# A change to a kernel

A Trainium2 kernel in raw Bass. Each change is traced through the code before it is run; then its result is given, and at the end why.

## The inputs

From the reference program:

~~~python
D_MODEL = 1024
BATCH = 1
SEQ = 256
DEPTH = 2
HEAD_DIM = 64
FOX_HEADS = 4
NSA_HEADS = 6
NSA_KV_HEADS = 2
DSA_HEADS = 6
MIX_WIDTH = (FOX_HEADS + NSA_HEADS + DSA_HEADS) * HEAD_DIM
ROPE_THETA = 10000.0
Q_BLOCK = 128
NSA_Q_BLOCK = 64
CMP_LEN = 32
CMP_STRIDE = 16
CMP_HIDDEN = 2 * HEAD_DIM
SEL_BLOCK = 64
SEL_TOPN = 16
WINDOW = 512
IDX_HEADS = 4
IDX_DIM = 64
DSA_TOPK = 256
N_EXPERTS = 64
N_GROUPS = 8
TOPK_GROUPS = 4
MOE_TOPK = 8
EXPERT_DIM = 256
SHARED_DIM = 256
ROUTED_SCALE = 2.5
MOE_BLOCK = 256
ALPHA = (2 * DEPTH) ** 0.25
BETA = (8 * DEPTH) ** -0.25
LN_EPS = 1e-5
NEG = -1e30
FORCE = 1e6
N_IN = sum(width for _, width in SEGMENTS)
kernel_name = 'hybrid_fox_nsa_dsa_moe_deepnorm'
_drawn_inputs = setup_inputs
def setup_inputs(seed: int = 0) -> dict:
    key = jax.random.key(seed)
    ks = jax.random.split(key, 24)
    def nrm(k, shape, scale):
        return jax.random.normal(k, shape, jnp.float32) * scale
    L = DEPTH
    return {
        'x': nrm(ks[0], (BATCH, SEQ, D_MODEL), 1.0),
        'w_in': nrm(ks[1], (L, D_MODEL, N_IN), D_MODEL ** -0.5),
        'fox_forget_bias': 3.0 + nrm(ks[2], (L, FOX_HEADS), 0.5),
        'cmp_pos_k': nrm(ks[3], (L, CMP_LEN, HEAD_DIM), 0.1),
        'cmp_w1_k': nrm(ks[4], (L, CMP_LEN * HEAD_DIM, CMP_HIDDEN), (CMP_LEN * HEAD_DIM) ** -0.5),
        'cmp_w2_k': nrm(ks[5], (L, CMP_HIDDEN, HEAD_DIM), CMP_HIDDEN ** -0.5),
        'cmp_pos_v': nrm(ks[6], (L, CMP_LEN, HEAD_DIM), 0.1),
        'cmp_w1_v': nrm(ks[7], (L, CMP_LEN * HEAD_DIM, CMP_HIDDEN), (CMP_LEN * HEAD_DIM) ** -0.5),
        'cmp_w2_v': nrm(ks[8], (L, CMP_HIDDEN, HEAD_DIM), CMP_HIDDEN ** -0.5),
        'w_out': nrm(ks[9], (L, MIX_WIDTH, D_MODEL), MIX_WIDTH ** -0.5 * BETA),
        'ln1_g': 1.0 + nrm(ks[10], (L, D_MODEL), 0.01),
        'ln1_b': nrm(ks[11], (L, D_MODEL), 0.01),
        'w_router': nrm(ks[12], (L, D_MODEL, N_EXPERTS), D_MODEL ** -0.5),
        'b_router': nrm(ks[13], (L, N_EXPERTS), 0.01),
        'w_gate': nrm(ks[14], (L, N_EXPERTS, D_MODEL, EXPERT_DIM), D_MODEL ** -0.5),
        'w_up': nrm(ks[15], (L, N_EXPERTS, D_MODEL, EXPERT_DIM), D_MODEL ** -0.5),
        'w_down': nrm(ks[16], (L, N_EXPERTS, EXPERT_DIM, D_MODEL), EXPERT_DIM ** -0.5 * BETA),
        'ws_gate': nrm(ks[17], (L, D_MODEL, SHARED_DIM), D_MODEL ** -0.5),
        'ws_up': nrm(ks[18], (L, D_MODEL, SHARED_DIM), D_MODEL ** -0.5),
        'ws_down': nrm(ks[19], (L, SHARED_DIM, D_MODEL), SHARED_DIM ** -0.5 * BETA),
        'ln2_g': 1.0 + nrm(ks[20], (L, D_MODEL), 0.01),
        'ln2_b': nrm(ks[21], (L, D_MODEL), 0.01),
    }
def setup_inputs(seed=0):
    import zlib
    import numpy as np
    out = dict(_drawn_inputs(seed))
    spreads = {}
    factors = {'cmp_pos_k': 4.265}
    for name, (base, spread) in spreads.items():
        noise = np.random.default_rng([zlib.crc32(name.encode()), seed]).standard_normal(out[name].shape)
        drawn = base * np.exp(spread * noise) if base else spread * noise
        out[name] = jnp.asarray(drawn.astype(out[name].dtype))
    for name, factor in factors.items():
        out[name] = (out[name] * factor).astype(out[name].dtype)
    return out
~~~

## The kernel

This version passes the check below. Parts that the changes do not touch are left out, as marked.

~~~python
import numpy as np
import concourse.bass as bass
from concourse import mybir
from contextlib import ExitStack
F32 = mybir.dt.float32
F32R = mybir.dt.float32r
BF16 = mybir.dt.bfloat16
I32 = mybir.dt.int32
ALU = mybir.AluOpType
ACT = mybir.ActivationFunctionType
AX = mybir.AxisListType.X
P = 128
DEPTH, D, T = 2, 1024, 256
TT = T // P
KD = D // P
HD = 64
# ... lines 17 to 23 left out
STREAM = [("in", c) for c in range(7)] + [("cmp", 0), ("cmp", 1)] + [("in", c) for c in range(7, 11)] + [("out", n) for n in range(4)]
SPLIT_IN = [n for n, (what, c) in enumerate(STREAM) if what == "in" and c >= 2]
SPLIT_OUT = [n for n, (what, c) in enumerate(STREAM) if what == "out"]
SPLIT = SPLIT_IN + SPLIT_OUT
# ... lines 28 to 34 left out
NE, EF = 64, 256
# ... lines 36 to 38 left out
SLOTS = 64
ROUNDS = T // SLOTS
EW = KD * 2 * EF + (EF // P) * D
EGU = KD * 2 * EF
# ... lines 43 to 68 left out
        self.eng, self.sem, self.n = eng, sem, 0
# ... lines 70 to 72 left out
    def link(self, ins):
        self.mark(ins)
        self.eng.wait_ge(self.sem, self.n)
# ... lines 76 to 82 left out
def build(nc, x, pieces, rows, small, moe_w, ws, router, lnw, consts, out, dbg=None):
    ctx = ExitStack()
    with ctx:
        at = [(nc.sbuf_base + 63) // 64 * 64]
        def place(name, shape, dt=F32, where=None):
            size = int(np.prod(shape[1:])) * (2 if dt == BF16 else 4)
            size = (size + 31) // 32 * 32
            start = at[0] if where is None else where[0]
            t = nc.alloc_sbuf_tensor_at(name, shape, dt, offset=start)
            if where is None:
# ... lines 93 to 96 left out
        ex = [place(f"expert_weights{s}", [P, 2, EW]) for s in range(2)]
        sp_at = [at[0] - 8 * EW]
# ... lines 99 to 112 left out
        assert at[0] - shared_at == EW * 4
# ... lines 114 to 146 left out
        misc_c = place("misc_c", [P, TT * 16 + TT + SLOTS + 4])
        cvis = misc_c[:, 0:TT * 16].rearrange("p (t c) -> p t c", t=TT)
        anyvis = misc_c[:, TT * 16:TT * 16 + TT]
        iota1 = misc_c[:, TT * 16 + TT:TT * 16 + TT + SLOTS]
        row_mix = misc_c[:, TT * 16 + TT + SLOTS:]
# ... lines 152 to 154 left out
        wsh = place("shared_weights", [P, EW], where=[shared_at])
# ... lines 156 to 159 left out
        xs = [place(f"x_part{j}", [P, TT, D], BF16, where=moe_at) for j in range(3)]
# ... lines 161 to 163 left out
        rest = place("x_rest", [P, TT, D], F32, where=[moe_at[0] - 8 * D])
        hot = [place(f"hot{s}", [P, TT, P], BF16, where=moe_at) for s in range(2)]
        hotT = [place(f"hotT{s}", [P, T], F32R, where=moe_at) for s in range(2)]
        h_sb = place("h_sb", [P, EF], F32, where=moe_at)
        hT = place("hT", [P, EF // P, P], F32, where=moe_at)
        sig = place("sig", [P, EF], F32, where=moe_at)
        assert moe_at[0] <= ring_end
        gw2 = place("gate_weights", [P, TT, NE, 3], BF16, where=ra)
        gwr = place("gate_rest", [P, NE], F32, where=ra)
        gslot = place("gate_slot", [P, 2], F32, where=ra)
        flag = place("overflow", [1, 1], I32, where=ra)
        rsm = place("route_small", [P, 24], F32, where=ra)
        assert ra[0] <= route_at + 4 * 2 * CPAIRS * CROWS + 4 * PIECE, ra[0] - route_at
        sh_at = [ln_at + 4 * (2 * D + 5 * TT * NE)]
        shT = place("shared_hT", [P, 2, T], F32, where=sh_at)
        shS = place("shared_sig", [P, 2, T], F32, where=sh_at)
        assert sh_at[0] <= route_at
        bank = [ctx.enter_context(nc.psum_tensor(f"bank{b}", [P, 512], F32))[:, :] for b in range(8)]
        names = []
        def sem(name):
            s = ctx.enter_context(nc.semaphore(name))
            names.append(s)
            return s
        once = ctx.enter_context(nc.semaphore("constants_loaded"))
# ... lines 188 to 194 stand in the diff
        proj = sem("projected")
        out_dve, out_act = sem("projection_rotated"), sem("projection_copied")
        hq_dve, hq_act = sem("rotated_heads"), sem("plain_heads")
        turned, turned_out = sem("heads_transposed"), sem("heads_in_sbuf")
        dots, dots_out = sem("index_dots"), sem("index_relu")
        dots_free = sem("index_relu_used")
        dmask_ready = sem("dsa_mask_ready")
        misc_rd, gate_exp, gates_ready = sem("misc_ready"), sem("gate_exp"), sem("gates_ready")
        fabs, fln, lf_ready, cum, c_ready = sem("fox_abs"), sem("fox_ln"), sem("fox_log_forget"), sem("fox_cumsum"), sem("fox_rows_ready")
        blk_ready, hid, gelu_u, gelu_e, gelu_ready = sem("cmp_blocks"), sem("cmp_hidden"), sem("gelu_arg"), sem("gelu_exp"), sem("gelu_ready")
        kv_ps, kv_sb = sem("cmp_kv"), sem("cmp_kv_sb")
        sc_ps, sc_sub, sc_exp, pc_ready = sem("cmp_scores"), sem("cmp_shifted"), sem("cmp_exp"), sem("cmp_probs")
        s_ready, m_ready, e_ready, p_ready = sem("scores"), sem("row_max"), sem("exps"), sem("probs")
        pt_ps, pt_sb, pv, o_sb = sem("probs_turned"), sem("probsT_ready"), sem("values_added"), sem("heads_out")
        mix = sem("mixed")
        ln_var, ln_rs, ln_half = sem("ln_variance"), sem("ln_rstd0"), sem("ln_half_normalised")
        ln_done, ln_done_pool = sem("ln_done_by_vector"), sem("ln_done_by_gpsimd")
        pad_ready, hg_ps, hg_sb = sem("block_padding_zero"), sem("gelu_turned"), sem("geluT_ready")
        split_a, split_rest, split_b, split_c = sem("x_part0_ready"), sem("x_rest_ready"), sem("x_part1_ready"), sem("x_part2_ready")
        logits, lg_exp, sel_ready, ranks, routed_ready = sem("router_logits"), sem("router_exp"), sem("selected"), sem("ranks"), sem("routes_ready")
        sh_ps, sh_exp, sh_gate = sem("shared_gate_up"), sem("shared_sigmoid"), sem("shared_silu")
        sh_up, sh_h = sem("shared_up_sb"), sem("shared_h")
        dve_own, act_own, pool_own = sem("vector_order"), sem("scalar_order"), sem("pool_order")
        class Sweep:
            def __init__(self, tag):
                self.hot, self.gat, self.xg, self.hotT = sem(tag + "hot_ready"), sem(tag + "gathered"), sem(tag + "gathered_sb"), sem(tag + "hotT_ready")
                self.gu, self.ex, self.h = sem(tag + "gate_up"), sem(tag + "sigmoid"), sem(tag + "h_ready")
                self.ht_ps, self.ht = sem(tag + "h_transposed"), sem(tag + "hT_ready")
                self.dn, self.yh, self.yl, self.sc = sem(tag + "down"), sem(tag + "y_hi_ready"), sem(tag + "y_lo_ready"), sem(tag + "added_back")
        main, over = Sweep("main_"), Sweep("over_")
# ... lines 225 to 234 left out
        def parts_ready(eng, n):
            if n in LO_VECTOR:
                eng.wait_ge(lo_dve, LO_VECTOR.index(n) + 1)
            else:
                eng.wait_ge(lo_pool, LO_POOL.index(n) + 1)
        def hi_free(eng, n):
            q = SPLIT.index(n)
# ... lines 242 to 247 left out
        def hi_of(n):
            return piece_hi[SPLIT.index(n) % HI_RING]
# ... lines 250 to 253 left out
        def proj_out(c):
            if c in ROPE_PIECES:
                return out_dve, 2 * ROPE_PIECES.index(c) + 1
            if c in (4, 5):
                return hq_ready(c)
            return out_act, 2 * [2, 3, 6].index(c) + 1
        def hq_ready(c):
            if c in ROPE_PIECES:
                return hq_dve, 2 * ROPE_PIECES.index(c) + 1
            return hq_act, 2 * [3, 4, 5].index(c) + 1
# ... lines 264 to 272 left out
        def copy_xT(act, turned_, ready, first, t, banks):
            for g in range(2):
                act.wait_ge(turned_, first + 2 * t + g + 1)
                act.copy(xT[:, 4 * g:4 * g + 4, t * P:(t + 1) * P], banks[g].rearrange("p (k c) -> p k c", k=4)).then_inc(ready, 1)
        with nc.Block() as block:
            @block.sync
            def _(sp):
                for dst, src in ((x_sb[:, :, :], x.rearrange("b (t p) d -> p (b t) d", p=P)),
                                 (ident[:, :], consts["ident"])):
                    sp.dma_start(dst, src).then_inc(x_ld, 16)
                sp.dma_start(piece[0][:, :, :], pieces[DEPTH - 1, 0].rearrange("p (k c) -> p k c", k=KD)).then_inc(early_piece, 16)
                for dst, src in ((cmask_f[:, :], consts["cmask"]),
# ... lines 285 to 287 left out
                    sp.dma_start(dst, src).then_inc(once, 16)
                sp.wait_ge(early_piece, 16)
                sp.wait_ge(once, 16 * 5)
# ... lines 291 to 294 left out
                    turn_x(pe, early_ps, t, (bank[4 + 2 * t], bank[5 + 2 * t]))
            @block.scalar
            def _(act):
                for t in range(TT):
                    copy_xT(act, early_ps, early_sb, 0, t, (bank[4 + 2 * t], bank[5 + 2 * t]))
            @block.vector
            def _(dve):
                dve.wait_ge(x_ld, 32)
                dve.wait_ge(once, 16 * 5)
                nc.vector.tensor_copy(identb[:, :], ident[:, :])
                for a in range(2):
                    nc.vector.tensor_copy(cmask[:, a, :], cmask_f[:, :])
        with nc.Fori(0, DEPTH) as layer:
            def of(t):
                return t[bass.ds(layer, 1)]
            with nc.Block() as block:
                @block.sync
                def _(sp):
                    def load_piece(n):
                        if n >= RING:
                            what, m = STREAM[n - RING]
                            if what == "in":
                                sp.wait_ge(proj, 2 * m + 2)
                            else:
                                sp.wait_ge(hid, 1)
# ... lines 320 to 326 stand in the diff
                        load_piece(n)
                    sp.dma_start(smalls[:, :], of(small).rearrange("l p c -> p (l c)")).then_inc(small_ld, 16)
# ... lines 329 to 355 stand in the diff
                        with sp.Fori(0, ROUNDS - 1) as r:
                            with sp.Fori(0, PAIRS) as n:
                                sp.wait_ge(over.sc, r * PAIRS + n + 1)
                                sp.dma_start(ex[0][:, :, :], of(moe_w)[0, bass.ds(n * 2, 2)].rearrange("e p c -> p e c")).then_inc(over_ld, 16)
                        sp.wait_ge(over.sc, (ROUNDS - 1) * PAIRS + 1)
                    with sp.Else():
                        sp.nop()
                    sp.dma_start(piece[0][:, :, :], of(pieces)[0, 0].rearrange("p (k c) -> p k c", k=KD)).then_inc(piece_ahead, 16)
                    sp.wait_ge(piece_ahead, 16)
                @block.tensor
                def _(pe):
                    def three_products(out_, n, t, ks):
                        cols = slice(t * P, (t + 1) * P)
                        hi, lo = hi_of(n), piece_lo[n % RING]
                        for k in ks:
                            pe.matmul(out_, x_hi[:, k, cols], hi[:, k, :], start=(k == 0), stop=False)
                            pe.matmul(out_, x_hi[:, k, cols], lo[:, k, :], start=False, stop=False)
                            mm = pe.matmul(out_, x_lo[:, k, cols], hi[:, k, :], start=False, stop=(k == KD - 1))
                        return mm
                    def project(c, between=None):
                        n = STREAM.index(("in", c))
                        if n in SPLIT:
                            parts_ready(pe, n)
                            pe.wait_ge(xlo_ready, 2)
                        elif n > 0:
                            pe.wait_ge(piece_ld[n % RING], piece_count(n))
                        for t in range(TT):
# ... lines 383 to 385 left out
                            if n in SPLIT:
                                for k in range(KD):
                                    if between is not None and t == 0:
# ... lines 389 to 396 left out
                    def turn_heads(c):
                        for t in range(TT):
                            j = turns.index((c, t))
# ... lines 400 to 428 left out
                    def cmp_hidden():
                        pe.wait_ge(c_ready, 2)
                        for kv in range(2):
                            n = STREAM.index(("cmp", kv))
# ... lines 433 to 435 left out
                        for i in range(CPAIRS):
                            for kv in range(2):
                                n = STREAM.index(("cmp", kv))
# ... lines 439 to 453 left out
                    def cmp_scores(j):
                        if j == 0:
                            pe.wait_ge(kv_sb, 2)
                            pe.wait_ge(turned_out, 2 * TURNED.index(8) + 2)
# ... lines 458 to 463 left out
                    def scores(u):
# ... lines 465 to 468 left out
                        if u < 2:
                            pe.wait_ge(out_dve, 2 * ROPE_PIECES.index(9 + u) + 2)
                            pe.wait_ge(turned_out, 2 * TURNED.index(5) + 2)
# ... lines 472 to 509 left out
                    def add_values(v):
                        what, u = TURNS[v]
                        pe.wait_ge(pt_sb, v + 1)
                        if what == "unit":
                            kind, o, i = UNITS[u]
                            first, last = kind != "win", kind not in ("slc", "win")
                            if first and o >= 2:
# ... lines 517 to 520 left out
                            for h in range(2):
                                pe.matmul(ob[h * HD:(h + 1) * HD, 0:T], vbuf[:, 0, values(kind, h, i)], probT[v % 2][:, h, 0:T], start=first, stop=False, skip_group_check=True)
# ... lines 523 to 566 left out
                    for t in range(TT):
                        for n in range(N_OUT_PIECES):
                            m = STREAM.index(("out", n))
# ... lines 570 to 594 left out
                    for t in range(TT):
                        route(t)
                        for f in range(2):
                            mm = shared_gate_up(f, t, bank[6][:, (f * TT + t) * P:(f * TT + t + 1) * P])
                    mm.then_inc(sh_ps, 1)
                    for t in range(TT):
                        mm = shared_gate_up(2, t, bank[0][:, t * P:(t + 1) * P])
                    mm.then_inc(sh_ps, 1)
                    pe.wait_ge(sel_ready, 1)
                    sel0, sel1 = rt[:, 2, 0, :], rt[:, 2, 1, :]
                    pe.matmul(bank[4][:, 0:NE], upper[:, 0, 0:P], sel0, start=True, stop=True)
                    pe.matmul(bank[4][:, NE:2 * NE], upper[:, 0, P:T], sel0, start=True, stop=False)
                    pe.matmul(bank[4][:, NE:2 * NE], upper[:, 1, P:T], sel1, start=False, stop=True)
                    pe.matmul(bank[4][0:1, 2 * NE:3 * NE], ones[:, 0:1], sel0, start=True, stop=False)
                    pe.matmul(bank[4][0:1, 2 * NE:3 * NE], ones[:, 0:1], sel1, start=False, stop=True).then_inc(ranks, 1)
                    A, B, C, R = bank[4], bank[5], bank[6], bank[7]
                    R_hot = R[:, 0:P].bitcast(BF16)
                    def shared_down(t, c):
                        pe.wait_ge(sh_h, 1)
                        for f in range(2):
                            pe.matmul(bank[2 * t + c][:, :], shT[:, f, t * P:(t + 1) * P], wsh[:, EGU + f * D + c * 512:EGU + f * D + (c + 1) * 512],
                                      start=False, stop=False, skip_group_check=True)
                    def shared_part(n):
                        if n < TT:
# ... lines 619 to 643 stand in the diff
                            mm = pe.transpose(R[:, T + f * P:T + (f + 1) * P], h_sb[:, f * P:(f + 1) * P], ident[:, :])
                        mm.then_inc(sw.ht_ps, 1)
                    def down(sw, W, k):
                        pe.wait_ge(sw.ht, k)
                        for c in range(2):
                            for f in range(2):
                                for e in range(2):
                                    mm = pe.matmul((A, B)[c][e * SLOTS:(e + 1) * SLOTS, :], hT[:, f, e * SLOTS:(e + 1) * SLOTS],
                                                   W[:, e, EGU + f * D + c * 512:EGU + f * D + (c + 1) * 512], start=(f == 0), stop=(f == 1))
                        mm.then_inc(sw.dn, 1)
                    def add_back(sw, par, k, last=False, opens=False):
                        pe.wait_ge(sw.yl, k)
                        pe.wait_ge(sw.hotT, k)
                        for t in range(TT):
                            for c in range(2):
                                for y in (y_hi, y_lo):
                                    mm = pe.matmul(bank[2 * t + c][:, :], hotT[par][:, t * P:(t + 1) * P], y[:, c * 512:(c + 1) * 512],
                                                   start=(opens and y is y_hi), stop=False, skip_group_check=True)
                            if last:
                                mm.then_inc(combined, 1)
# ... lines 664 to 673 stand in the diff
                            pe.wait_ge(main.hotT, n + 1)
                            gather(main, 1 - s, n + 1, n + 2)
                        if last:
                            add_back(main, 1 - s, n)
                        turn_h(main, n + 1)
                        if early:
                            shared_part(n)
                        if not first and not last:
                            add_back(main, 1 - s, n, opens=early and n == 1)
                        pe.wait_ge(dn_ld[s], 16 * i + 16)
                        if not last:
                            pe.wait_ge(main.xg, 2 * (n + 2))
# ... lines 686 to 693 stand in the diff
                    with pe.Fori(early_pairs // 2, PAIRS // 2 - 1) as i:
                        step(1, 2 * i + 1, i)
                        step(0, 2 * i + 2, i + 1)
                    step(1, PAIRS - 1, PAIRS // 2 - 1, last=True)
                    add_back(main, 1, PAIRS, last=True)
                    more = pe.value_load(flag[0:1, 0:1], min_val=0, max_val=1)
                    with pe.If(more > 0):
                        pe.nop().then_inc(over.sc, 1)
                        with pe.Fori(0, ROUNDS - 1) as r:
                            with pe.Fori(0, PAIRS) as n:
                                k = r * PAIRS + n + 1
                                gather(over, 0, n, k)
                                pe.wait_ge(over_ld, 16 * k)
                                gate_up(over, 0, ex[0], k)
                                turn_h(over, k)
                                down(over, ex[0], k)
                                add_back(over, 0, k)
                    with pe.Else():
                        pe.nop()
                    for t in range(TT):
                        normalised(pe, 1, t)
                        turn_x(pe, xt_ps, t, (bank[4 + 2 * t], bank[5 + 2 * t]))
                @block.scalar
                def _(act):
# ... lines 718 to 734 left out
                    def read_turned(c):
                        for t in range(TT):
                            j = 2 * TURNED.index(c) + t
# ... lines 738 to 756 left out
                            act.nop().then_inc(turned_out, 1)
# ... lines 758 to 815 left out
                    def exps(u):
# ... lines 817 to 825 left out
                        act.nop().then_inc(e_ready, 1)
# ... lines 827 to 837 left out
                    for v, (what, u) in enumerate(TURNS):
# ... lines 839 to 849 left out
                        act.nop().then_inc(pt_sb, 1)
                        if v >= 1:
                            heads_out(v - 1)
                    heads_out(len(TURNS) - 1)
                    def deviation(first, t):
                        act.wait_ge(ln_var, first + t + 1)
                        act.activation(ln_s[:, t, 16:17], ln_s[:, t, 15:16], ACT.Sqrt).then_inc(ln_rs, 1)
                    def split_x(t):
                        act.copy(xs[0][:, t, :], x_sb[:, t, :]).then_inc(split_a, 1)
                    def router_out(t):
                        act.wait_ge(logits, t + 1)
                        act.activation(rt[:, 0, t, :], bank[5][:, t * NE:(t + 1) * NE], ACT.Sigmoid).then_inc(lg_exp, 1)
                    deviation(0, 0)
                    copy_xT(act, xt_ps, xt_sb, 0, 0, (bank[4], bank[5]))
                    deviation(0, 1)
                    act.wait_ge(mix, TT)
                    split_x(0)
                    router_out(0)
                    copy_xT(act, xt_ps, xt_sb, 0, 1, (bank[2], bank[3]))
                    router_out(1)
                    split_x(1)
                    for t in range(TT):
                        act.wait_ge(split_rest, t + 1)
                        act.copy(xs[1][:, t, :], rest[:, t, :]).then_inc(split_b, 1)
                    act.wait_ge(sh_ps, 1)
                    act.activation(shS[:, :, :].rearrange("p f c -> p (f c)"), bank[6], ACT.Sigmoid).then_inc(sh_exp, 1)
                    act.wait_ge(sh_ps, 2)
# ... lines 877 to 883 stand in the diff
                        act.copy(xgT[par][:, 0:4, :], A[:, :].rearrange("p (k c) -> p k c", k=4)).then_inc(sw.xg, 1)
                    def y_high(sw, par, k):
                        act.wait_ge(sw.dn, k)
                        act.wait_ge(sw.hotT, k)
                        for c in range(2):
                            act.activation(y_hi[:, c * 512:(c + 1) * 512], (A, B)[c][:, :], ACT.Copy, scale=gslot[:, par:par + 1]).then_inc(sw.yh, 1)
                    def step(s, n, last=False, early=False):
                        sigmoid(main, n + 1)
                        if not last:
                            read_gathered(main, 1 - s, n + 2)
                        if early and n < TT:
                            act.wait_ge(sh_ps, 3 + n)
                            act.copy(shT[:, 1, n * P:(n + 1) * P], C[:, 0:P]).then_inc(sh_up, 1)
                        y_high(main, s, n + 1)
                    read_gathered(main, 0, 1)
                    for n in range(3):
                        step(n % 2, n, early=True)
                    with act.Fori(1, PAIRS // 2 - 1) as i:
                        step(1, 2 * i + 1)
                        step(0, 2 * i + 2)
                    step(1, PAIRS - 1, last=True)
                    more = act.value_load(flag[0:1, 0:1], min_val=0, max_val=1)
                    with act.If(more > 0):
                        with act.Fori(0, ROUNDS - 1) as r:
# ... lines 908 to 912 left out
                    with act.Else():
                        act.nop()
# ... lines 915 to 919 left out
                def _(pool):
# ... lines 921 to 923 left out
                    def split_lo(n):
                        if n in SPLIT_OUT:
# ... lines 926 to 928 left out
                        else:
                            pool.wait_ge(hi_ready, SPLIT.index(n) + 1)
# ... lines 931 to 939 left out
                    def scale_half(first):
                        for t in range(TT):
                            pool.wait_ge(ln_half, first + t + 1)
                            pool.wait_ge(ln_ld, 16 * (2 if first else 1))
# ... lines 944 to 948 left out
                    for t in range(TT):
                        pool.wait_ge(split_a, t + 1)
                        G.tensor_tensor(rest[:, t, :], x_sb[:, t, :], xs[0][:, t, :], ALU.subtract).then_inc(split_rest, 1)
                    for t in range(TT):
                        pool.wait_ge(split_b, t + 1)
                        G.tensor_tensor(xs[2][:, t, :], rest[:, t, :], xs[1][:, t, :], ALU.subtract).then_inc(split_c, 1)
# ... lines 955 to 959 left out
                def _(dve):
                    own = Order(dve, dve_own)
                    V = nc.vector
                    def rotate(c):
                        for t in range(TT):
                            j = 2 * TURNED.index(c) + t
                            slot = (2 * c + t) % 4
                            dve.wait_ge(proj, 2 * c + t + 1)
                            if c >= 7:
                                prev = {7: 5, 8: 4, 9: 7, 10: 8}[c]
                                dve.wait_ge(turned, 2 * TURNED.index(prev) + t + 1)
# ... lines 971 to 979 left out
                            dve.nop().then_inc(out_dve, 1)
                            own.link(V.tensor_tensor(hq[:, slot, :], hq[:, slot, :], rope_tmp[:, :], ALU.add))
                            dve.nop().then_inc(hq_dve, 1)
# ... lines 983 to 997 left out
                    def index_sum(i):
                        for h in range(2):
# ... lines 1000 to 1008 left out
                            dve.nop().then_inc(dots_free, 1)
                    def index_top():
# ... lines 1011 to 1018 left out
                        own.link(V.tensor_scalar(score[:, :], score[:, :], -2.0e38, NEG, ALU.is_gt, ALU.mult))
# ... lines 1020 to 1023 left out
                    def blocks(kv):
# ... lines 1025 to 1032 left out
                        dve.nop().then_inc(blk_ready, 1)
                    def split_lo(n):
                        dve.wait_ge(hi_ready, SPLIT.index(n) + 1)
# ... lines 1036 to 1060 left out
                    def normalise(u):
# ... lines 1062 to 1073 left out
                        dve.nop().then_inc(p_ready, 1)
# ... lines 1075 to 1078 left out
                    c1 = float(np.sqrt(2 / np.pi))
# ... lines 1080 to 1103 left out
                    dve.nop().then_inc(sc_sub, 1)
                    rotate(10)
                    def cmp_norm():
# ... lines 1107 to 1115 left out
                        dve.nop().then_inc(pc_ready, 1)
# ... lines 1117 to 1127 left out
                    def norm(first, ready, counts):
                        for t in range(TT):
                            if ready is not None:
# ... lines 1131 to 1138 left out
                            dve.wait_ge(ln_rs, first + t + 1)
# ... lines 1140 to 1147 left out
                            if cut:
                                xx = x_sb[:, t, 0:cut]
                                own.link(V.tensor_scalar(xx, xx, ln_s[:, t, 12:13], r, ALU.subtract, ALU.mult))
                                dve.wait_ge(ln_ld, 16 * (2 if first else 1))
# ... lines 1152 to 1155 left out
                    for t in range(TT):
                        dve.wait_ge(lg_exp, t + 1)
                        own.link(V.tensor_tensor(sb[:, t, :], sg[:, t, :], biases[:, FOX:FOX + NE], ALU.add))
                        grp, tk, gm = rsm[:, 0:8], rsm[:, 8:16], rsm[:, 16:24]
                        for g in range(NGRP):
                            own.mark(V.max(gw[:, t, g * 8:(g + 1) * 8], sb[:, t, g * 8:(g + 1) * 8]))
                        own.settle()
                        best = gw[:, t, :].rearrange("p (g c) -> p g c", g=NGRP)
                        own.link(V.tensor_reduce(grp, best[:, :, 0:2], AX, ALU.add))
                        own.link(V.max(tk, grp))
                        own.link(V.tensor_scalar(gm, grp, tk[:, 3:4], None, ALU.is_gt))
                        own.link(V.tensor_scalar(rk[:, t, 0:8], grp, tk[:, 3:4], None, ALU.is_equal))
                        own.link(V.tensor_reduce(rk[:, t, 24:25], gm, AX, ALU.add))
                        own.link(V.tensor_tensor_scan(rk[:, t, 8:16], ones[:, 0:8], rk[:, t, 0:8], rk[:, t, 24:25], ALU.mult, ALU.add))
                        own.link(V.tensor_scalar(rk[:, t, 8:16], rk[:, t, 8:16], 4.0, None, ALU.is_le))
                        own.link(V.tensor_tensor(rk[:, t, 0:8], rk[:, t, 0:8], rk[:, t, 8:16], ALU.mult))
                        own.link(V.tensor_tensor(gm, gm, rk[:, t, 0:8], ALU.max))
                        own.link(V.tensor_scalar(rk[:, t, 16:24], gm, -NEG, NEG, ALU.mult, ALU.add))
                        sbg = sb[:, t, :].rearrange("p (g c) -> p g c", g=NGRP)
                        gmb = gm.unsqueeze(2).broadcast_to([P, NGRP, 8])
                        own.link(V.tensor_tensor(sbg, sbg, gmb, ALU.mult))
                        own.link(V.tensor_tensor(sbg, sbg, rk[:, t, 16:24].unsqueeze(2).broadcast_to([P, NGRP, 8]), ALU.add))
                        own.link(V.max(tk, sb[:, t, :]))
                        own.link(V.match_replace(sb[:, t, :], tk, sb[:, t, :], TAKEN))
                        own.link(V.tensor_scalar(sl[:, t, :], sb[:, t, :], -2.0e38, None, ALU.is_le))
                    own.link(V.tensor_tensor(gw, sg, sl, ALU.mult))
# ... lines 1182 to 1198 stand in the diff
                        for t in range(TT):
                            for e in range(2):
                                ins = V.tensor_scalar(hot[par][:, t, e * SLOTS:(e + 1) * SLOTS], iota1,
                                                      rk[:, t, bass.ds(n * 2 + e, 1)], sl[:, t, bass.ds(n * 2 + e, 1)], ALU.is_equal, ALU.mult)
                                own.mark(ins)
                        own.settle()
                        dve.nop().then_inc(sw.hot, 1)
                    def read_gathered(sw, par, k):
                        dve.wait_ge(sw.gat, k)
                        V.tensor_copy(xgT[par][:, 4:8, :], B[:, :].rearrange("p (k c) -> p k c", k=4)).then_inc(sw.xg, 1)
                    def read_hotT(sw, par):
                        own.mark(V.tensor_copy(hotT[par][:, :], R_hot))
                        for e in range(2):
                            rows_ = slice(e * SLOTS, (e + 1) * SLOTS)
                            own.mark(V.tensor_reduce(gslot[rows_, par:par + 1], R[rows_, P + 3 * e:P + 3 * e + 3], AX, ALU.add))
                        own.settle()
                        dve.nop().then_inc(sw.hotT, 1)
                    def silu(sw, k):
                        dve.wait_ge(sw.ex, k)
                        own.link(V.tensor_tensor(sig[:, :], sig[:, :], C[:, 0:EF], ALU.mult))
                        V.tensor_tensor(h_sb[:, :], sig[:, :], C[:, EF:2 * EF], ALU.mult).then_inc(sw.h, 1)
                    def read_hT(sw, k):
                        dve.wait_ge(sw.ht_ps, k)
                        V.tensor_copy(hT[:, :, :].rearrange("p f c -> p (f c)"), R[:, T:T + EF]).then_inc(sw.ht, 1)
                    def y_low(sw, par, k):
                        for c in range(2):
                            dve.wait_ge(sw.yh, 2 * k + (c - 1))
                            own.mark(V.scalar_tensor_tensor(y_lo[:, c * 512:(c + 1) * 512], (A, B)[c][:, :], gslot[:, par:par + 1],
                                                            y_hi[:, c * 512:(c + 1) * 512].bitcast(F32), ALU.mult, ALU.subtract))
                        own.settle()
                        dve.nop().then_inc(sw.yl, 1)
                    def step(s, n, first=False, last=False):
                        if not last:
                            one_hot(main, 1 - s, n + 1)
                        silu(main, n + 1)
                        if not last:
                            read_gathered(main, 1 - s, n + 2)
                        read_hT(main, n + 1)
                        if not last:
                            if not first:
                                dve.wait_ge(main.sc, n)
                            read_hotT(main, 1 - s)
                        y_low(main, s, n + 1)
                        own.restart()
                    own.restart()
                    one_hot(main, 0, 0)
# ... lines 1245 to 1250 stand in the diff
                    with dve.Fori(0, PAIRS // 2 - 1) as i:
                        step(1, 2 * i + 1)
                        step(0, 2 * i + 2)
                    step(1, PAIRS - 1, last=True)
                    dve.wait_ge(main.sc, PAIRS - 1)
                    own.restart()
                    more = dve.value_load(flag[0:1, 0:1], min_val=0, max_val=1)
                    with dve.If(more > 0):
                        with dve.Fori(0, ROUNDS - 1) as r:
                            dve.wait_ge(combined, TT)
                            own.link(V.tensor_scalar(rk, rk, float(SLOTS), None, ALU.subtract))
                            own.restart()
                            with dve.Fori(0, PAIRS) as n:
                                k = r * PAIRS + n + 1
                                dve.wait_ge(over.sc, k)
                                one_hot(over, 0, n)
                                read_gathered(over, 0, k)
                                read_hotT(over, 0)
                                silu(over, k)
                                read_hT(over, k)
                                y_low(over, 0, k)
                                own.restart()
                        dve.wait_ge(over.sc, (ROUNDS - 1) * PAIRS + 1)
                    with dve.Else():
                        dve.nop()
# ... lines 1276 to 1281 left out
        with nc.Block() as block:
            @block.sync
            def _(sp):
                sp.dma_start(out.rearrange("b (t p) d -> p (b t) d", p=P), x_sb[:, :, :]).then_inc(stored, 16)
                sp.wait_ge(stored, 16)
def shape_constants():
    i = np.arange(P)
    tok = np.arange(T)
    half = HD // 2
    inv = np.float32(10000.0) ** (-np.arange(half, dtype=np.float32) * np.float32(2.0 / HD))
# ... lines 1292 to 1299 left out
    misc = np.concatenate([cvis.reshape(TT, P, 16).transpose(1, 0, 2).reshape(P, TT * 16),
                           vis.any(1).astype(np.float32).reshape(TT, P).T,
                           np.broadcast_to(np.arange(1, SLOTS + 1, dtype=np.float32), (P, SLOTS)),
# ... lines 1303 to 1331 left out
def lay_out(inputs):
# ... lines 1333 to 1339 left out
    for c, cols in enumerate(column_order()):
        n = STREAM.index(("in", c))
        pieces[:, n, :, :, :len(cols)] = w_in[:, :, :, cols]
    for n, name in enumerate(("cmp_w1_k", "cmp_w1_v")):
        pieces[:, STREAM.index(("cmp", n))] = by_partition(g[name]).reshape(L, P, KD, PIECE)
# ... lines 1345 to 1347 left out
    for n in range(N_OUT_PIECES):
        pieces[:, STREAM.index(("out", n))] = w_out[:, :, :, n * PIECE:(n + 1) * PIECE]
# ... lines 1350 to 1355 left out
    def expert(gate, up, down):
        n = gate.shape[0]
        o = np.empty((n, P, EW), np.float32)
        gu = o[:, :, :EGU].reshape(n, P, KD, 2, EF)
        gu[:, :, :, 0] = gate.reshape(n, KD, P, EF).transpose(0, 2, 1, 3)
        gu[:, :, :, 1] = up.reshape(n, KD, P, EF).transpose(0, 2, 1, 3)
        o[:, :, :EGU] = gu.reshape(n, P, EGU)
        o[:, :, EGU:] = down.reshape(n, EF // P, P, D).transpose(0, 2, 1, 3).reshape(n, P, -1)
        return o
    moe = expert(g["w_gate"].reshape(L * NE, D, EF), g["w_up"].reshape(L * NE, D, EF), g["w_down"].reshape(L * NE, EF, D))
    return {
        "x": g["x"], "pieces": pieces.reshape(L, npieces, P, KD * PIECE), "rows": rows, "small": small,
        "moe_w": moe.reshape(L, NE, P, EW), "ws": expert(g["ws_gate"], g["ws_up"], g["ws_down"]),
# ... lines 1369 to 1384 left out
~~~

## The check

Each version is built for the chip and then run in the instruction-level simulator with its race detector on. The run must end, and the outputs must be finite and agree with the reference within bounds. A version can fail by a data race, a semaphore race, a deadlock, NaN or inf, wrong values, a read of memory that it has not written, or a refusal by the build. The simulator fills memory that was never written with NaN and refuses most reads of bytes that still belong to an earlier tile.

## Change 1, to the kernel above

~~~diff
--- before.py
+++ after.py
@@ -188,7 +188,7 @@
         x_ld = ctx.enter_context(nc.semaphore("x_loaded"))
         stored = ctx.enter_context(nc.semaphore("output_stored"))
         piece_ld = [sem(f"piece_loaded{s}") for s in range(RING)]
-        gu_ld = [sem(f"gate_up_loaded{s}") for s in range(2)]
+        gu_ld = [[sem(f"gate_up_half{h}_loaded{s}") for s in range(2)] for h in range(2)]
         dn_ld = [sem(f"down_loaded{s}") for s in range(2)]
         small_ld, ln_ld, ws_ld, wr_ld = sem("smalls_loaded"), sem("ln_rows_loaded"), sem("shared_loaded"), sem("router_loaded")
         xt_ps, xt_sb = sem("x_transposed"), sem("xT_ready")
@@ -320,7 +320,7 @@
                         sp.dma_start(piece[n % RING][:, :, :],
                                      of(pieces)[0, n].rearrange("p (k c) -> p k c", k=KD)).then_inc(piece_ld[n % RING], 16)
                     def load_pair(s, which, pair):
-                        a, b, ld = ((0, EGU, gu_ld), (EGU, EW, dn_ld))[which]
+                        a, b, ld = ((0, EGU // 2, gu_ld[0]), (EGU // 2, EGU, gu_ld[1]), (EGU, EW, dn_ld))[which]
                         sp.dma_start(ex[s][:, :, a:b],
                                      of(moe_w)[0, bass.ds(pair * 2, 2), :, a:b].rearrange("e p c -> p e c")).then_inc(ld[s], 16)
                     for n in range(1, RING):
@@ -329,27 +329,26 @@
                     sp.dma_start(biases[:, :], of(rows)[0].partition_broadcast(P)).then_inc(small_ld, 16)
                     for n in range(RING, N_IN_PIECES + 2 + N_OUT_PIECES):
                         load_piece(n)
-                        if n == SPLIT_OUT[1]:
-                            load_pair(0, 0, 0)
-                        if n == SPLIT_OUT[2]:
-                            load_pair(0, 1, 0)
+                        if n in SPLIT_OUT[:3]:
+                            load_pair(0, SPLIT_OUT.index(n), 0)
                     sp.wait_ge(o_sb, 8)
                     sp.dma_start(wsh[:, :], of(ws)[0]).then_inc(ws_ld, 16)
                     sp.dma_start(lnp[:, :, :].rearrange("p a d -> p (a d)"),
                                  of(lnw)[0, 0].partition_broadcast(P)).then_inc(ln_ld, 16)
                     sp.dma_start(wr[:, :, :].rearrange("p k e -> p (k e)"), of(router)[0]).then_inc(wr_ld, 16)
                     sp.wait_ge(mix, TT)
-                    for which in range(2):
+                    for which in range(3):
                         load_pair(1, which, 1)
                     normalised(sp, 0, TT - 1)
                     sp.dma_start(lnp[:, :, :].rearrange("p a d -> p (a d)"),
                                  of(lnw)[0, 1].partition_broadcast(P)).then_inc(ln_ld, 16)
                     with sp.Fori(1, PAIRS // 2) as i:
                         for s in range(2):
-                            sp.wait_ge(main.gu, 2 * i + (s - 1))
-                            load_pair(s, 0, 2 * i + s)
+                            for half in range(2):
+                                sp.wait_ge(main.gu, 4 * i + (2 * s - 3 + half))
+                                load_pair(s, half, 2 * i + s)
                             sp.wait_ge(main.dn, 2 * i + (s - 1))
-                            load_pair(s, 1, 2 * i + s)
+                            load_pair(s, 2, 2 * i + s)
                     sp.wait_ge(combined, TT)
                     more = sp.value_load(flag[0:1, 0:1], min_val=0, max_val=1)
                     with sp.If(more > 0):
@@ -619,25 +618,30 @@
                             shared_gate_up(3, n, C[:, 0:P]).then_inc(sh_ps, 1)
                         elif n > TT:
                             shared_down((n - 3) // 2, (n - 3) % 2)
-                    def gather(sw, par, n, k):
+                    def gather(sw, par, n, k, first=False):
                         pe.wait_ge(sw.hot, k)
                         H = hot[par]
                         for t in range(TT):
                             pe.transpose(R_hot[:, t * P:(t + 1) * P], H[:, t, :], identb[:, :])
-                        for t in range(TT):
-                            pe.matmul(R[:, P:P + 6], H[:, t, :], gw2[:, t, bass.ds(n * 2, 2), :].rearrange("p e h -> p (e h)"), start=(t == 0), stop=(t == TT - 1))
                         for d in range(KD):
                             o = (A, B)[d // 4][:, (d % 4) * P:(d % 4 + 1) * P]
                             for j in range(3 * TT):
-                                mm = pe.matmul(o, xs[j // TT][:, j % TT, d * P:(d + 1) * P], H[:, j % TT, :], start=(j == 0), stop=(j == 3 * TT - 1))
+                                pe.matmul(o, xs[j // TT][:, j % TT, d * P:(d + 1) * P], H[:, j % TT, :], start=(j == 0), stop=(j == 3 * TT - 1))
+                        if first:
+                            pe.wait_ge(routed_ready, 1)
+                        for t in range(TT):
+                            mm = pe.matmul(R[:, P:P + 6], H[:, t, :], gw2[:, t, bass.ds(n * 2, 2), :].rearrange("p e h -> p (e h)"), start=(t == 0), stop=(t == TT - 1))
                         mm.then_inc(sw.gat, 1)
-                    def gate_up(sw, par, W, k):
+                    def gate_up(sw, par, W, k, loaded=None):
                         pe.wait_ge(sw.xg, 2 * k)
                         for d in range(KD):
+                            if loaded is not None and d == KD // 2:
+                                pe.wait_ge(*loaded)
                             for e in range(2):
                                 mm = pe.matmul(C[e * SLOTS:(e + 1) * SLOTS, :], xgT[par][:, d, e * SLOTS:(e + 1) * SLOTS],
                                                W[:, e, d * 2 * EF:(d + 1) * 2 * EF], start=(d == 0), stop=(d == KD - 1))
-                        mm.then_inc(sw.gu, 1)
+                            if d % (KD // 2) == KD // 2 - 1:
+                                mm.then_inc(sw.gu, 1)
                     def turn_h(sw, k):
                         pe.wait_ge(sw.h, k)
                         for f in range(EF // P):
@@ -664,10 +668,10 @@
                         if not last:
                             mm.then_inc(sw.sc, 1)
                     def step(s, n, i, first=False, last=False, early=False):
-                        pe.wait_ge(gu_ld[s], 16 * i + 16)
+                        pe.wait_ge(gu_ld[0][s], 16 * i + 16)
                         if early and 0 < n <= TT:
                             pe.wait_ge(sh_up, n + 1)
-                        gate_up(main, s, ex[s], n + 1)
+                        gate_up(main, s, ex[s], n + 1, loaded=(gu_ld[1][s], 16 * i + 16))
                         if not last:
                             if not first:
                                 pe.wait_ge(main.yl, n)
@@ -686,8 +690,7 @@
                         down(main, ex[s], n + 1)
                     pe.wait_ge(split_b, TT)
                     pe.wait_ge(split_c, TT)
-                    pe.wait_ge(routed_ready, 1)
-                    gather(main, 0, 0, 1)
+                    gather(main, 0, 0, 1, first=True)
                     early_pairs = 1 + TT + 4
                     for n in range(early_pairs):
                         step(n % 2, n, n // 2, first=(n == 0), early=True)
@@ -877,7 +880,7 @@
                     act.copy(shT[:, 0, :], bank[0][:, 0:T]).then_inc(sh_up, 1)
                     A, B, C = bank[4], bank[5], bank[6]
                     def sigmoid(sw, k):
-                        act.wait_ge(sw.gu, k)
+                        act.wait_ge(sw.gu, 2 * k)
                         act.activation(sig[:, :], C[:, 0:EF], ACT.Sigmoid).then_inc(sw.ex, 1)
                     def read_gathered(sw, par, k):
                         act.wait_ge(sw.gat, k)
@@ -1182,17 +1185,16 @@
                     dve.nop().then_inc(sel_ready, 1)
                     own.link(V.tensor_reduce(rsm[:, 0:TT], gw, AX, ALU.add))
                     own.link(V.reciprocal(rsm[:, 2:2 + TT], rsm[:, 0:TT]))
-                    for t in range(TT):
+                    def gate_parts(t):
                         own.link(V.tensor_scalar(gw[:, t, :], gw[:, t, :], rsm[:, 2 + t:3 + t], ROUTED_SCALE, ALU.mult, ALU.mult))
                         own.link(V.tensor_copy(gw2[:, t, :, 0], gw[:, t, :]))
                         own.link(V.tensor_tensor(gwr[:, :], gw[:, t, :], gw2[:, t, :, 0], ALU.subtract))
                         own.link(V.tensor_copy(gw2[:, t, :, 1], gwr[:, :]))
                         own.link(V.tensor_tensor(gw2[:, t, :, 2], gwr[:, :], gw2[:, t, :, 1], ALU.subtract))
+                    gate_parts(0)
                     dve.wait_ge(ranks, 1)
                     own.link(V.tensor_copy(rk, bank[4][:, 0:TT * NE].rearrange("p (t e) -> p t e", t=TT)))
                     own.link(V.tensor_reduce(rsm[0:1, 8:9], bank[4][0:1, 2 * NE:3 * NE], AX, ALU.max))
-                    own.link(V.tensor_scalar(flag[0:1, 0:1], rsm[0:1, 8:9], float(SLOTS) + 0.5, None, ALU.is_gt))
-                    dve.nop().then_inc(routed_ready, 1)
                     A, B, C, R = bank[4], bank[5], bank[6], bank[7]
                     R_hot = R[:, 0:P].bitcast(BF16)
                     def one_hot(sw, par, n):
@@ -1245,6 +1247,9 @@
                     dve.wait_ge(sh_exp, 1)
                     s_all = shS[:, :, :].rearrange("p f c -> p (f c)")
                     V.tensor_tensor(s_all, s_all, bank[6], ALU.mult).then_inc(sh_gate, 1)
+                    gate_parts(1)
+                    own.link(V.tensor_scalar(flag[0:1, 0:1], rsm[0:1, 8:9], float(SLOTS) + 0.5, None, ALU.is_gt))
+                    dve.nop().then_inc(routed_ready, 1)
                     read_gathered(main, 0, 1)
                     read_hotT(main, 0)
                     step(0, 0, first=True)
~~~

### Trace

1. Hunks in order.
- `gu_ld` becomes a 2 by 2 list of semaphores, half by slot.
- `load_pair` takes three ranges: `0..EGU//2`, `EGU//2..EGU`, `EGU..EW`.
- SP loads pair 0 in three parts after the first three out pieces and pair 1 in three parts. Its loop waits on `main.gu` with `4*i + (2*s - 3 + half)`.
- `gather` moves the `R[:, P:P+6]` matmuls last, carrying `sw.gat`, and takes `first`.
- `gate_up` takes `loaded` and increments `sw.gu` twice.
- PE `step` waits on the two load semaphores.
- The first gather waits `routed_ready` inside.
- ACT `sigmoid` waits `2 * k`.
- DVE defers `gate_parts(1)`, `flag` and `routed_ready` past `one_hot(main, 0, 0)` and the shared silu.

2. New semaphores. All four come from `sem(...)`, so they join `names` as the two old ones did. The net growth is two, and the printed declarations are far below the 256 that the Trainium skill's overview page gives. The clearing lines are left out; membership in `names` is what the printed code offers.

3. Does the half boundary match the d split? `EGU = KD * 2 * EF` = 8*512 = 4096, half = 2048. `gate_up` reads `W[:, e, d*512:(d+1)*512]`; d=3 ends at 2048 and d=4 starts there. The inner wait is at `d == KD // 2` = 4. The first half is guarded by `pe.wait_ge(gu_ld[0][s], 16 * i + 16)`, the second by `pe.wait_ge(*loaded)`. Every byte read has its own wait.

4. Load counts per semaphore. Pair p = 2i+s is the (i+1)th load on `gu_ld[h][s]`, so the complete value is 16*i+16. The DMA page warns about two in-flight DMAs on one semaphore. Pair 2's first-half load waits for `main.gu` >= 1, which PE reaches only after waiting for pair 0's load at 16. Two loads of one half and slot are therefore never in flight together. The same holds for the second half, and `dn_ld` keeps its old rule.

5. SP reuse counts. Pair p overwrites pair p-2, whose `gate_up` is the (p-1)th; it makes `main.gu` 2(p-1)-1 after d=3 and 2(p-1) after d=7. With p = 2i+s the needed values are 4i+2s-3 and 4i+2s-2, exactly the formula for half 0 and 1.
- First trip, i=1: s=0 gives 1 and 2; s=1 gives 3 and 4.
- Middle, i=16, s=1: p=33 gives 63 and 64, the 32nd gate_up, which is pair 31.
- Last, i=31, s=1: p=63 gives 123 and 124, pair 61. The final total is 128.
The increments sit on the e=1 matmul, and the tensor engine page states that matmuls complete in program order, so the e=0 matmul is finished too. Only PE increments this semaphore.

6. Can SP and PE block each other? SP for pair 2 waits on pair 0's first half, second half, then `main.dn` >= 1. PE's work on pair 0 needs pairs 0 and 1 only for gathers and weights already issued. For pair 3 SP needs gu 3, 4 and dn 2; PE's pair 1 needs no pair 3. The chain always points to an earlier pair, so no cycle.

7. Other readers of `gu`. ACT's `sigmoid` is the remaining printed one: `act.wait_ge(sw.gu, 2 * k)`. For k=1 it waits 2, after d=7. In the overflow sweep PE calls `gate_up(over, 0, ex[0], k)` with `loaded=None`, yet the two increments happen regardless of `loaded`, so 2k is right there too. ACT's overflow body is left out, but it can only reach the count through a call; the scaled wait is inside the helper.

8. Earlier load of pair 0. Only the first half moves, from the second out piece to the first; the other two parts keep their old points or nearly so (the second half stays at `SPLIT_OUT[1]`, down at `SPLIT_OUT[2]`). Does anything live in `ex[0]` then? `sp_at = [at[0] - 8 * EW]` directly after the two `ex` places: one slot is 2*EW*4 = 8*EW bytes, so the overlay begins at `ex[1]`. Pair 1 still loads after `mix`. Lines 99 to 112 are left out, so an overlay on `ex[0]` cannot be excluded by reading, but no printed one exists. The previous layer's use of `ex[0]` ends with its Block.

9. Reordered `gather`. In R the transposes write columns 0 to P-1 of the bank, then A and B are filled, then `R[:, P:P+6]` with start at t=0 and accumulation at t=1. The PSUM page warns that `first_mm` clears bits of the whole bank; no other R matmul falls between t=0 and t=1, and the transposed data is kept, only bits clear. DVE reads R in `read_hotT` after `read_gathered`, which waits `sw.gat`. That increment now sits on the last matmul of the gather, so A, B and both R areas are finished. The longer R interval adds no DVE reader: `read_hT` for the previous pair precedes `main.hotT`/`yl`, on which PE waited.

10. Does the first gather start before banks 4 and 5 are free, now that `routed_ready` is inside? The DVE reads `bank[4]` twice through `own.link`, which waits for completion, then issues `one_hot(main, 0, 0)`, whose settle precedes the `sw.hot` increment. `pe.wait_ge(sw.hot, k)` with k=1 therefore covers them. ACT's last bank 5 reads, in `router_out`, increment `lg_exp`, which DVE waited on earlier. Old `routed_ready` was also before this `hot`, so `hot` already covered these bank reads, and nothing in those banks starts ahead of them.

11. Who writes `gw2` before PE reads it? t=0 by `gate_parts(0)`, t=1 by `gate_parts(1)`, both linked before the `routed_ready` nop. The first gather waits that before its `gw2` matmuls, and later gathers follow on PE. `gate_parts(1)` reads `gw[:, 1]` and `rsm[:, 3:4]`; `one_hot` writes only `hot`, and the shared silu writes `shS`, placed after the five `rt` planes. `rsm[0:1, 8:9]` is likewise untouched before `flag`. `gwr` is reused behind linked operations.

12. Deadlock through the deferral: DVE waits `sh_exp` before `routed_ready`; ACT gives it on `sh_ps` >= 1, which PE increments before the gather. ACT's earlier waits on `split_rest` come from Pool, not from the gather. It closes.

13. `flag` readers: PE waited `routed_ready`; ACT waited `main.gat`, SP `combined`, both raised by PE afterwards. DVE wrote it itself. `own` counts: links after the `restart` simply add to n until the next `restart` at the end of step 0; its body is left out, but nothing printed assumes a fixed count there. The `sh_gate` operation is unmarked and independent of the gate parts.

14. C in the first `gate_up`: PE waits `sw.xg` >= 2, whose DVE half is issued after the bank 6 multiply, and after more linked work now than before. The order is only stronger.

15. Weighing: no fault found. The riskiest new access is PE's read of `gw2[:, 1]` in the first gather, closed by `pe.wait_ge(routed_ready, 1)`; next is the half-slot reload, closed by the count in step 5. The remaining doubt is the unseen placement around `ex[0]`. The forecast is that the version passes.

Verdict before the run: it passes the check (chance of passing: 90 in 100).

### Result

The version passed the check.

## Why change 1 passed

A near version failed with a semaphore race:

~~~text
SemaphoreRace: PE (I-1853) waits for semaphore $109 gate_up_loaded1 >= 16, which can be met by SP (I-357) (incremented it to 16) and also by SP (I-362) (incremented it to 32): on hardware the wait may pass after either.
~~~

From that version to this one:

~~~diff
--- before.py
+++ after.py
@@ -189,5 +189,5 @@
         stored = ctx.enter_context(nc.semaphore("output_stored"))
         piece_ld = [sem(f"piece_loaded{s}") for s in range(RING)]
-        gu_ld = [sem(f"gate_up_loaded{s}") for s in range(2)]
+        gu_ld = [[sem(f"gate_up_half{h}_loaded{s}") for s in range(2)] for h in range(2)]
         dn_ld = [sem(f"down_loaded{s}") for s in range(2)]
         small_ld, ln_ld, ws_ld, wr_ld = sem("smalls_loaded"), sem("ln_rows_loaded"), sem("shared_loaded"), sem("router_loaded")
@@ -321,5 +321,5 @@
                                      of(pieces)[0, n].rearrange("p (k c) -> p k c", k=KD)).then_inc(piece_ld[n % RING], 16)
                     def load_pair(s, which, pair):
-                        a, b, ld = ((0, EGU // 2, gu_ld), (EGU // 2, EGU, gu_ld), (EGU, EW, dn_ld))[which]
+                        a, b, ld = ((0, EGU // 2, gu_ld[0]), (EGU // 2, EGU, gu_ld[1]), (EGU, EW, dn_ld))[which]
                         sp.dma_start(ex[s][:, :, a:b],
                                      of(moe_w)[0, bass.ds(pair * 2, 2), :, a:b].rearrange("e p c -> p e c")).then_inc(ld[s], 16)
@@ -669,8 +669,8 @@
                             mm.then_inc(sw.sc, 1)
                     def step(s, n, i, first=False, last=False, early=False):
-                        pe.wait_ge(gu_ld[s], 32 * i + 16)
+                        pe.wait_ge(gu_ld[0][s], 16 * i + 16)
                         if early and 0 < n <= TT:
                             pe.wait_ge(sh_up, n + 1)
-                        gate_up(main, s, ex[s], n + 1, loaded=(gu_ld[s], 32 * i + 32))
+                        gate_up(main, s, ex[s], n + 1, loaded=(gu_ld[1][s], 16 * i + 16))
                         if not last:
                             if not first:
~~~

The weak place is the split weight load: one `ex[s]` slot is now filled by separate DMAs for the two gate/up halves, and PE starts on the first half before the second must have landed. What keeps it right is one semaphore per half and slot, `gu_ld[0][s]` and `gu_ld[1][s]`, each waited at `16 * i + 16`. The next load of the same half and slot is issued only after PE's `main.gu` increment for the old half, so no two loads on one semaphore are in flight together.

The near version put both halves on `gu_ld[s]` and waited `32 * i + 16`, then `32 * i + 32`. Its message names the wait on `gate_up_loaded1 >= 16`, which SP's increment to 16 and SP's increment to 32 can both meet: for pair 1, the two half loads, issued back to back by `for which in range(3)`. The rule comes from the DMA page: a DMA's 16 is made of engine completions that finish independently, so two DMAs in flight on one semaphore can fill the count together while the first half is still partly stale. The message states the same hazard. All three hunks that differ are needed: declaration, `load_pair`, and the waits.

On a chip. No chip run of this version is shown, and a pass in the simulator leaves that open.

The trace in hindsight. The forecast was right. Steps 3 to 5 decided it: each half has its own wait, each semaphore one load in flight, and the formula, which gives 1 and 2, then 3 and 4 on the first trip, is right for every trip. Step 5 is false in part: its samples at i=16 and i=31 and its total of 128 take 64 pairs. `NE` is 64 and each pair loads two experts (`bass.ds(pair * 2, 2)`), so there are 32 pairs and `sp.Fori(1, PAIRS // 2)` ends at i=15. The last waits, for pair 31, are 59 and 60, the 30th `gate_up`, which is pair 29, and the final total is 64. The formula and the forecast do not depend on the error. Step 7 holds: besides SP's waits of step 5, no other printed line waits on `gu`.

Step 8 rested on left-out lines for overlays on `ex[0]`, step 7 on ACT's unseen overflow body, step 13 on the unseen `own` code. The pass settles the `ex[0]` and `own` doubts in the simulator; whether the overflow branch was taken is not shown.

To carry over. When one load is split into several DMAs that are waited for separately, check that no wait's count can be met by another of the DMAs in its place: where it can, as at `gate_up_loaded1 >= 16` in the near version, separate semaphores cure it.
